# A change to a kernel

A Trainium2 kernel in raw Bass. Each change is traced through the code before it is run; then its result is given, and at the end why.

## The inputs

From the reference program:

~~~python
D_MODEL = 1024
BATCH = 1
SEQ = 128
DEPTH = 2
DEC_BATCH = 1
DEC_SEQ = 512
PAST_LEN = 128
GRID_W = 64
N_BRANCH = 4
BRANCH_W = 256
CONV_W = 3
GQA_HEADS = 4
GQA_KV_HEADS = 2
GQA_GROUP = GQA_HEADS // GQA_KV_HEADS
GQA_HEAD_DIM = 64
RET_HEADS = 4
RET_KEY_DIM = 64
RET_VAL_DIM = 64
RET_CHUNK = 128
DIFF_HEADS = 4
DIFF_HEAD_DIM = 32
Q_BLOCK = 128
ROPE_THETA = 10000.0
EPS = 1e-6
GQA_Q_W = GQA_HEADS * GQA_HEAD_DIM
GQA_KV_W = GQA_KV_HEADS * GQA_HEAD_DIM
RET_QK_W = RET_HEADS * RET_KEY_DIM
RET_V_W = RET_HEADS * RET_VAL_DIM
DIFF_QK_W = DIFF_HEADS * 2 * DIFF_HEAD_DIM
DIFF_V_W = DIFF_HEADS * 2 * DIFF_HEAD_DIM
IN_WIDTHS = (
    BRANCH_W, BRANCH_W, BRANCH_W, BRANCH_W,
    GQA_Q_W, GQA_KV_W, GQA_KV_W, BRANCH_W,
    RET_QK_W, RET_QK_W, RET_V_W, BRANCH_W,
    DIFF_QK_W, DIFF_QK_W, DIFF_V_W, BRANCH_W,
)
IN_W = sum(IN_WIDTHS)
kernel_name = "hybrid_prefix_diffusion_step"
~~~

The reference program's inputs, by name, type and shape:

~~~text
x_prompt: float32 [1, 128, 1024]
x_sample: float32 [1, 512, 1024]
cache_gqa_k: float32 [1, 2, 128, 2, 64]
cache_gqa_v: float32 [1, 2, 128, 2, 64]
cache_diff_k: float32 [1, 2, 128, 4, 2, 32]
cache_diff_v: float32 [1, 2, 128, 4, 64]
state_ret: float32 [1, 2, 2, 4, 64, 64]
c: float32 [1, 1024]
c_ctx: float32 [1024]
w_ada: float32 [2, 1024, 3072]
b_ada: float32 [2, 3072]
norm_gain: float32 [2, 1024]
w_in: float32 [2, 1024, 3840]
conv_w: float32 [2, 3, 256]
gqa_q_gain: float32 [2, 64]
gqa_k_gain: float32 [2, 64]
ret_decay: float32 [2, 2, 4]
diff_lambda: float32 [2, 4, 32]
diff_norm_gain: float32 [2, 64]
w_branch: float32 [2, 4, 256, 1024]
w_mgate: float32 [2, 1024, 4096]
w_out: float32 [2, 1024, 1024]
final_gain: float32 [1024]
~~~

## The kernel

This version passes the check below. Parts that the changes do not touch are left out, as marked.

~~~python
import math
from contextlib import ExitStack
import concourse.bass as bass
import concourse.mybir as mybir
from concourse.alu_op_type import AluOpType as ALU
ACT = mybir.ActivationFunctionType
AX = mybir.AxisListType
F32 = mybir.dt.float32
F32R = mybir.dt.float32r
P = 128
DM = 1024
KT = DM // P
DEPTH = 2
NT = 5
TOK = NT * P
HALF = TOK // 2
GRID_W = 64
RAW = 2
EARLY = 4
CW = 256
WK = KT + 2
EPS = 1e-6
KEYS = 5 * P
CTX_KEYS = 5
O_SCALE = 2.0 ** -30
LAMBDA_INIT = [0.8 - 0.6 * math.exp(-0.3 * l) for l in range(DEPTH)]
A_BG, A_CG, A_IN, A_GATE = 0, 256, 512, 768
B_Q, B_KV, B_GATE = 1024, 1280, 1536
C_Q, C_K, C_V, C_GATE = 1792, 2048, 2304, 2560
D_Q, D_K, D_V, D_GATE = 2816, 3072, 3328, 3584
R_GAIN, R_BADA, R_CONV, R_CTX, R_C, R_END = 0, 16, 64, 76, 84, 92
C_ID, C_ONE, C_RF, C_GF, C_RB, C_GB, C_POS, C_HALF, C_END = 0, 128, 256, 384, 512, 640, 768, 772, 780
ROPE_B, ROPE_D = 4 * 2 * 64, 4 * 2 * 32
class Step:
    def __init__(self, kind, l=0, br="", t=0, h=0, n=0, kt=0, what="", part=0, comps=(), src="", col=0, branch=None,
                 c=0, blk=0, half=0, j=0, pi=0, dest="", b=0, k=0, q=0, of=None):
        self.of = of
        self.kind, self.l, self.br, self.t, self.h, self.n, self.kt = kind, l, br, t, h, n, kt
        self.what, self.part, self.comps, self.src, self.col, self.branch = what, part, comps, src, col, branch
        self.c, self.blk, self.half, self.j, self.pi, self.dest, self.b, self.k, self.q = c, blk, half, j, pi, dest, b, k, q
def spread(main, side):
    out, at = [], 0
    for i, m in enumerate(main):
        out += m
        upto = (i + 1) * len(side) // len(main)
        for s in side[at:upto]:
            out += s
        at = upto
    return out
def staged(rows):
    n = max(g for g, _, _ in rows) + 1
    out = [[] for _ in range(n)]
    for g, _, steps in sorted(rows, key=lambda r: (r[0], r[1])):
        out[g] += steps
    return out
def key_groups(l, br):
    rows = []
    for i, kt in enumerate([0, CTX_KEYS, 1, 2, 3, 4]):
        rows.append((i, 5, [Step("cat", l=l, br=br, what="k", kt=kt)]))
        rows.append((i + 1, 0, [Step("turn", l=l, br=br, what="k", kt=kt)]))
    return staged(rows)
# ... lines 62 to 105 left out
        rows.append((g + 3, 7, [Step("onorm", l=l, br="C", t=t, part=0)]))
        rows.append((g + 3, 8, [Step("onorm", l=l, br="C", t=t, part=1)]))
        rows.append((g + 4, 0, [Step("yturn", l=l, br="C", t=t)]))
        g += 2
    return staged(rows)
def make_plan():
    plan = []
    n_chunk = [0]
    def chunk(l, src, col, branch=None):
        c = Step("load", l=l, n=n_chunk[0], src=src, col=col, branch=branch)
        n_chunk[0] += 1
        return c
    def pieces(c):
        return [Step("split", l=c.l, n=c.n, part=i, of=c) for i in range(4 if c.branch is None else 5)]
    early = [Step("asplit", l=0, c=c, q=1) for c in range(8)]
    later = [(0, c) for c in range(8, 12)] + [(1, c) for c in range(12)]
    for l in range(DEPTH):
        phases = []
        def tok(src, col, dest):
            c = chunk(l, src, col)
            return c, [[Step("ztok", l=l, n=c.n, t=t, dest=dest)] for t in range(NT)]
        def feat(col, dest):
            c = chunk(l, "w_in", col)
            return c, [[Step("zfeat", l=l, n=c.n, blk=b, half=h, dest=dest)] for b in range(2) for h in range(2)]
        def gates(i, pi, q):
            c = chunk(l, "w_mgate", i * DM + q * CW, branch=i)
            return c, [[Step("gate", l=l, n=c.n, blk=b, half=h),
                        Step("branch", l=l, n=c.n, blk=b, half=h, j=2 * q + b, pi=pi)]
                       for b in range(2) for h in range(2)]
        p1 = [tok("w_in", D_K, "dk"), tok("w_in", D_Q, "dq")]
        pa = [feat(A_CG, "cg"), feat(A_IN, "in")]
# ... lines 137 to 147 left out
        def units(ch):
            out = []
            for c, us in ch:
                for k, u in enumerate(us):
                    out += [[("chunk", c, 2, 1)] * (k == 0) + [Step("pass", l=l, n=c.n, q=0, of=u[0])], [Step("pass", l=l, n=c.n, q=1, of=u[0])], u]
            return out
        def pair(two):
            (ck, _), (cq, _) = two
            k, q = units(two[:1]), units(two[1:])
            k[0][0], q[0] = ("chunk", ck, 1, 1), q[0][1:]
            q[9] = [("chunk", cq, 1, 1)] + q[9]
            kt, qt = ([sum(x[3 * t:3 * t + 3], []) for t in range(NT)] for x in (k, q))
            out = [kt[0]]
            for t in range(NT - 1):
                out += [kt[t + 1], qt[t]]
            return out + [qt[NT - 1]]
# ... lines 164 to 205 left out
        body += flat(m[:9]) + spread(m[9:], key_groups(l, "B") + query_groups(l, "B"))
# ... lines 207 to 226 left out
            if l + 1 < DEPTH:
                body += [Step("scales", l=l + 1)] * (t == 0) + [Step("hstat", l=l + 1, t=t)]
                body += [Step("xout", l=l, t=t)]
            else:
                body += [Step("ynorm", l=l, t=t - 1, part=0)] * (t > 0)
                body += [Step("ynorm", l=l, t=t - 1, part=1)] * (0 < t < NT - 1) + [Step("ystat", l=l, t=t)]
                body += [Step("ynorm", l=l, t=i, part=p) for i, p in ((t - 1, 1), (t, 0), (t, 1))] * (t == NT - 1)
        plan += body
    chunks = [e[1] for e in plan if isinstance(e, tuple)]
    nxt = {c.n: d for c, d in zip(chunks, chunks[1:])}
    out, due, passes = [], [], 0
    for e in plan:
        if isinstance(e, tuple):
            _, c, delay, gap = e
            if later and (c.branch in (1, 2) or (c.src == "w_in" and C_Q <= c.col < D_Q)):
                l, a = later.pop(0)
                load = Step("asplit", l=l, c=a)
                due += [(passes + delay + 1, load), (passes + delay + 5, Step("ada", l=l, c=a, of=load)),
                        (passes + delay + 7, Step("adat", l=l, c=a))]
            if c.n in nxt:
                due.append((passes + delay, nxt[c.n]))
                due += [(passes + delay + gap * i, p) for i, p in enumerate(pieces(nxt[c.n]))]
            continue
        out.append(e)
        if e.kind == "pass":
            passes += 1
            out += [s for at, s in due if at == passes]
            due = [(at, s) for at, s in due if at > passes]
    assert not later and not due
    return number(out)
def number(plan):
    n = dict.fromkeys(("big", "big_act", "out", "bk", "tg", "tp", "hturn", "to", "sc", "maps", "exps", "rscore",
                       "adat", "pieces", "raw", "pow", "es", "head", "comb", "cat", "hstat", "ysplit", "msplit", "mod",
                       "qturn", "kdecay", "qdecay", "ada", "asplit", "vec", "bkd"), 0)
    raw_total = [0] * EARLY
    chunk_used = {}
    pieces_of, es_turn, head_to, qslot_sc, last_big = {}, {}, {}, {}, {}
    raws, comb_of, v_tiles = {}, {}, {}
    for s in plan:
        k = s.kind
        s.before = dict(n)
        if k in ("load", "asplit"):
            s.raw = n["raw"]
            s.slot = s.raw % (EARLY if k == "asplit" and s.q == 1 else RAW)
            s.last = raws.get(s.slot)
            raws[s.slot] = s
            raw_total[s.slot] += 32 if k == "load" and s.branch is not None else 16
            s.raw_target = raw_total[s.slot]
            n["raw"] += 1
            if k == "asplit":
                s.a = n["asplit"]
                n["asplit"] += 1
        if k == "split":
            s.rows = (2 * s.part, 2 * s.part + 2)
            s.used = chunk_used.get(s.n - 2)
            n["pieces"] += 1
            s.of.last_piece = s.piece = n["pieces"]
            pieces_of[s.n] = n["pieces"]
        if k == "ada":
            s.a = n["ada"]
            n["ada"] += 1
            assert s.of.a == s.a
        if k in ("ztok", "zfeat", "gate", "out"):
            s.big = n["big"]
            s.bank = s.big % 2
            s.pieces = pieces_of[s.n]
            s.bank_free = last_big.get(s.bank)
            n["big"] += 1
            chunk_used[s.n] = (n["big"], chunk_used.get(s.n, (0, 0))[1])
            if k == "out":
                n["out"] += 1
                last_big[s.bank] = ("out", n["out"])
            else:
                n["big_act"] += 1
# ... lines 301 to 311 left out
            else:
                n["bkd"] += 1
        if k == "gate" or (k == "zfeat" and s.dest in ("gate", "agate")):
            s.tg = n["tg"]
            n["tg"] += 1
        if k == "branch":
            s.tg = n["tg"] - 1
            if s.pi == 0:
                n["mod"] = n["tg"]
        if k in ("turn", "pt", "hturn", "rturn"):
            s.tp = n["tp"]
            s.tp_h = n["hturn"]
            n["tp"] += 1
        if k == "hturn":
            n["hturn"] += 1
        if k in ("pv", "oturn", "yturn", "delta", "rout", "adat"):
            s.to = n["to"]
            n["to"] += 1
        if k in ("map", "rscore"):
            s.sc = n["sc"]
            s.sc_exp, s.sc_sm = n["exps"], n["rscore"]
            n["sc"] += 1
            if k == "map":
                s.map = n["maps"]
                n["maps"] += 1
                s.exp = n["exps"]
                n["exps"] += len(s.comps)
                s.es = n["es"]
                n["es"] += len(s.comps)
                assert all(s.es + c < 4 or s.es + c - 4 in es_turn for c in range(len(s.comps)))
                s.e_free = [es_turn.get(s.es + c - 4, 0) for c in range(len(s.comps))]
# ... lines 343 to 396 left out
        if s.kind in ("oturn", "rout"):
# ... lines 398 to 408 left out
        if s.kind in ("hstat", "ystat"):
# ... lines 410 to 413 left out
def build(nc, t_in, t_out, x_mid, gate_rows):
    plan = make_plan()
    ctx = ExitStack()
    with ctx:
        def sb(name, shape, dt=F32):
            return ctx.enter_context(nc.sbuf_tensor(name, shape, dt))
        def bank(name, cols=512):
            return ctx.enter_context(nc.psum_tensor(name, [P, cols], F32))
        def sem(name):
            return ctx.enter_context(nc.semaphore(name))
        h_hi = sb("h_hi", [P, KT, TOK], F32R)
        h_lo = sb("h_lo", [P, KT, TOK], F32R)
        w_raw = sb("w_raw", [P, RAW, WK, CW])
        w_hi = sb("w_hi", [P, 2, WK, CW], F32R)
        w_lo = sb("w_lo", [P, 2, WK, CW], F32R)
        merged = sb("merged", [P, KT, TOK])
        za = sb("za", [P, NT, 512])
        zv = sb("zv", [P, NT + 1, 256])
        k_stack = sb("k_stack", [P, 8, 6 * P], F32R)
        q_stack = sb("q_stack", [P, 2, 4, P], F32R)
        work = sb("work", [P, 4 * TOK + 2 * TOK + 1024])
        y_hi = sb("y_hi", [P, 2, TOK], F32R)
        y_lo = sb("y_lo", [P, 2, TOK], F32R)
        gy = sb("gy", [P, 2, TOK])
        tg = sb("tg", [P, 2, HALF])
        ra = sb("ra", [P, 512])
        rb = sb("rb", [P, 512])
        ada_rows = sb("ada_rows", [P, CW])
        o_s = sb("o_s", [P, 2, 256])
        cst = sb("cst", [P, 256])
        small = sb("small", [P, C_END - C_HALF])
        mask = sb("mask", [P, DEPTH, 4, P])
        rope_b = sb("rope_b", [P, 4, 2, 64])
        rope_d = sb("rope_d", [P, 4, 2, 32])
        cols = sb("cols", [P, R_END])
        cond_w = sb("cond_w", [P, 2 * KT + 32])
        mod = sb("mod", [P, DEPTH, 24, 2])
        gs = sb("gs", [P, KT, 2])
        qk_gain = sb("qk_gain", [P, DEPTH, 2, 64])
        d_gain = sb("d_gain", [P, DEPTH, 64])
        neg_lam = sb("neg_lam", [P, DEPTH])
        lg = sb("lg", [P, DEPTH, 2, 4])
        dq = sb("dq", [P, DEPTH, 4, 2])
        dk = sb("dk", [P, DEPTH, 4, 2])
# ... lines 458 to 465 left out
        e_sum = sb("e_sum", [P, 8])
        e_inv = sb("e_inv", [P, 2, 4, 2])
        ratio = sb("ratio", [P, 4])
        ident, ones = cst[:, 0:P], cst[:, P:2 * P]
        E, PT, CAT = 0, 4 * TOK, 6 * TOK
        catb = work[:, CAT:CAT + 1024]
        x_res = [za[:, 0:2, :].rearrange("p a b -> p (a b)"), za[:, 2:4, :].rearrange("p a b -> p (a b)"),
                 zv[:, 0:4, :].rearrange("p a b -> p (a b)"), work[:, E:E + 1024],
                 work[:, E + 1024:E + 2048]]
        gate_bc = work[:, PT:PT + 2048].rearrange("p (c n) -> p c n", c=2)
        final_gain = merged[:, 0:2, :].rearrange("p a b -> p (a b)")[:, 0:DM]
        mflat = merged[:, :, :].rearrange("p a b -> p (a b)")
        x_scaled = lambda l, t: mflat[:, (t % 2) * DM:(t % 2 + 1) * DM] if l else x_res[t]
        def raw_slot(i):
            return w_raw[:, i, 0:KT, :] if i < RAW else mflat[:, KT * CW * (i - RAW):KT * CW * (i - RAW + 1)].rearrange("p (k n) -> p k n", k=KT)
        def raw_rows(s):
            a, b = s.rows
            return raw_slot(s.of.slot)[:, a:b, :] if b <= KT else w_raw[:, s.of.slot, a:b, :]
        hf = [mflat[:, 2 * DM:3 * DM], mflat[:, 3 * DM:4 * DM]]
        squares = mflat[:, 4 * DM:5 * DM]
        cond = cond_w[:, 0:2 * KT].rearrange("p (k c) -> p k c", c=2)
        o_fm = rb[:, 256:512]
        gflat = gy[:, :, :].rearrange("p a b -> p (a b)")
        table, tanh_c = gflat[:, 0:P], gflat[:, P:P + 2 * KT]
        shape_c = work[:, PT:PT + C_HALF - C_RF]
        rel, pos = shape_c[:, 0:4 * P].rearrange("p (a n) -> p a n", a=4), shape_c[:, 4 * P:4 * P + 4]
        decay = work[:, PT + 5 * P:PT + 9 * P]
        neg_half = small[:, 0:8]
        rt = work[:, E:E + 1024].rearrange("p (k n) -> p k n", k=8)
        states = work[:, E + 1024:E + 2048].rearrange("p (c h n) -> p c h n", c=4, h=4)
        ctx_state = work[:, E + 2048:E + 2304].rearrange("p (h n) -> p h n", h=4)
        kdec = work[:, PT:PT + 512].rearrange("p (h a n) -> p h a n", h=4, a=2)
        smask = work[:, PT + 512:PT + 1024].rearrange("p (h n) -> p h n", h=4)
        G = [bank("G0"), bank("G1")]
        BK = bank("BK")
        S = bank("S", 1024)
        TP = bank("TP", 1024)
        TO = bank("TO")
        raw_in = [sem(f"raw_in{i}") for i in range(EARLY)]
        small_in = sem("small_in")
        tables_in, cols_ready, tanh_done, cond_ready = sem("tables_in"), sem("cols_ready"), sem("tanh_done"), sem("cond_ready")
        ada_used = sem("ada_used")
        mask_exp, mask_done = sem("mask_exp"), sem("mask_done")
        params_in, consts_in, cache_in = sem("params_in"), sem("consts_in"), sem("cache_in")
        x_in, xr_in = [sem(f"x_in{t}") for t in range(NT)], sem("xr_in")
        state_in, gain_in = sem("state_in"), sem("gain_in")
        hi_done, lo_done = sem("hi_done"), sem("lo_done")
        big_done, big_evac, out_evac = sem("big_done"), sem("big_evac"), sem("out_evac")
        bk_done, bk_evac, tg_used = sem("bk_done"), sem("bk_evac"), sem("tg_used")
        tp_done, tp_evac, h_half = sem("tp_done"), sem("tp_evac"), sem("h_half")
        to_done, to_evac = sem("to_done"), sem("to_evac")
        sc_done, max_ready, exp_done, sm_done, comb_done = sem("sc_done"), sem("max_ready"), sem("exp_done"), sem("sm_done"), sem("comb_done")
        cat_hi, cat_lo = sem("cat_hi"), sem("cat_lo")
        pow_ask, pow_done = sem("pow_ask"), sem("pow_done")
        sq_done, xs_done = sem("sq_done"), sem("xs_done")
        hh_done, hl_done = sem("hh_done"), sem("hl_done")
        y_ready, yh_done, yl_done = sem("y_ready"), sem("yh_done"), sem("yl_done")
# ... lines 523 to 545 left out
        def raw_chunk(s):
            w = t_in["w_ada" if s.kind == "asplit" else s.src][s.l]
            col = s.c * CW if s.kind == "asplit" else s.col
            return w[:, col:col + CW].rearrange("(k p) c -> p k c", p=P)
        block = ctx.enter_context(nc.Block())
        @block.sync
        def _(sp):
            sp.dma_start(table[R_CTX:R_C, :], t_in["c_ctx"].rearrange("(r c) -> r c", c=P)).then_inc(tables_in, 16)
            sp.dma_start(table[R_C:R_END, :], t_in["c"].rearrange("b (r c) -> (b r) c", c=P)).then_inc(tables_in, 16)
            sp.dma_start(cst[:, :], t_in["consts"][:, 0:256]).then_inc(tables_in, 16)
            sp.dma_start(table[R_GAIN:R_BADA, :], t_in["norm_gain"].rearrange("l (r c) -> (l r) c", c=P)).then_inc(tables_in, 16)
            sp.dma_start(table[R_BADA:R_CONV, :], t_in["b_ada"].rearrange("l (r c) -> (l r) c", c=P)).then_inc(tables_in, 16)
            sp.dma_start(table[R_CONV:R_CTX, :], t_in["conv_w"].rearrange("l k (r c) -> (l k r) c", c=P)).then_inc(tables_in, 16)
            sp.dma_start(small[:, :], t_in["consts"][:, C_HALF:C_END]).then_inc(small_in, 16)
            for s in plan:
                if s.kind in ("load", "asplit"):
                    if s.last and s.last.kind == "load":
                        sp.wait_ge(lo_done, s.last.last_piece)
                    elif s.last:
                        sp.wait_ge(ada_used, s.last.a + 1)
                    sp.dma_start(raw_slot(s.slot), raw_chunk(s)).then_inc(raw_in[s.slot], 16)
                    if s.kind == "load" and s.branch is not None:
                        q = (s.col % DM)
                        sp.dma_start(w_raw[:, s.slot, KT:WK, :],
                                     t_in["w_branch"][s.l, s.branch][:, q:q + CW].rearrange("(k p) c -> p k c", p=P)
                                     ).then_inc(raw_in[s.slot], 16)
                if s.kind == "ynorm":
                    sp.wait_ge(x_new, 2 * s.t + s.part + 1)
                    half = slice(512 * s.part, 512 * s.part + 512)
                    sp.dma_start(y_tile(s.t)[:, half], x_res[s.t][:, half]).then_inc(y_stored, 16)
            sp.wait_ge(y_stored, 32 * NT)
        @block.gpsimd
        def _(pool):
            for t in range(2):
                pool.dma_start(x_res[t], x_tile(0, t)).then_inc(x_in[t], 16)
# ... lines 581 to 583 left out
            for s in plan:
                if s.kind == "hstat":
                    if s.t == 0:
                        if s.l > 0:
                            pool.wait_ge(to_done, s.before["to"])
                        pool.dma_start(kc[:, :], t_in["cache_diff_k"][0, s.l].rearrange("t h c d -> t (h c d)")).then_inc(cache_in, 16)
                        pool.dma_start(zv[:, NT, :], t_in["cache_diff_v"][0, s.l].rearrange("t h d -> t (h d)")).then_inc(cache_in, 16)
                if s.kind == "ztok" and s.t == 0:
                    if s.dest in ("dk", "dv"):
# ... lines 593 to 597 left out
                    if s.dest == "bkv":
                        pool.wait_ge(to_done, s.before["to"])
                        pool.wait_ge(cat_lo, s.before["cat"])
                        pool.dma_start(kc[:, 0:P], t_in["cache_gqa_k"][0, s.l].rearrange("t h d -> t (h d)")).then_inc(cache_in, 16)
                        pool.dma_start(zv[:, NT, 0:P], t_in["cache_gqa_v"][0, s.l].rearrange("t h d -> t (h d)")).then_inc(cache_in, 16)
                        pool.wait_ge(big_evac, s.before["big_act"] + 1)
                        pool.dma_start(t_out["gqa_v"][0, s.l].rearrange("t h d -> t (h d)"), zv[:, 0, 0:P]).then_inc(cache_out, 16)
                    if s.dest == "ck":
                        pool.wait_ge(tp_done, s.before["tp"])
                        for d, (c, p0) in enumerate([(0, 0), (3, 64)]):
                            pool.dma_start(states[p0:p0 + 64, c, :, :], t_in["state_ret"][0, s.l, d].rearrange("h k v -> k h v")).then_inc(state_in, 16)
                if s.kind == "vec" and s.br == "B":
                    if s.part == 0:
                        pool.wait_ge(pow_ask, s.pow)
                        pool.tensor_tensor(rs[:, 0:6], st[:, 0:6], neg_half[:, 0:6], ALU.pow).then_inc(pow_done, 1)
                    elif s.t == 0:
                        pool.wait_ge(vec_done, vec_index[(s.l, "B", 0)])
                        pool.dma_start(t_out["gqa_k"][0, s.l].rearrange("t h d -> t (h d)"), za[:, 0, 256:384]).then_inc(cache_out, 16)
                if s.kind == "hstat":
                    pool.wait_ge(pow_ask, s.pow)
                    pool.tensor_tensor(rs[:, s.t:s.t + 1], st[:, s.t:s.t + 1], neg_half[:, 0:1], ALU.pow).then_inc(pow_done, 1)
                if s.kind == "onorm" and s.part == 0:
                    pool.wait_ge(pow_ask, s.pow)
                    pool.tensor_tensor(rs[:, 0:4], st[:, 0:4], neg_half[:, 0:4], ALU.pow).then_inc(pow_done, 1)
                if s.kind == "delta" and s.t == 0:
                    pool.wait_ge(to_evac, s.to + 1)
                    for d in range(2):
                        pool.dma_start(t_out["state"][0, s.l, d].rearrange("h k v -> k h v"), ctx_state[64 * d:64 * d + 64, :, :]).then_inc(cache_out, 16)
                if s.kind == "gate_out":
                    pool.wait_ge(to_evac, s.before["to"])
                    pool.wait_ge(tp_evac, s.before["tp"])
                    pool.wait_ge(cache_out, 16 * 6 * (s.l + 1))
                    for c in range(2):
                        pool.dma_start(gate_rows[s.l, c].rearrange("(k p) -> p k", p=P), mod[:, s.l, 2 * KT:3 * KT, c],
                                       allow_slow_non_contiguous=True).then_inc(gate_out, 16)
                if s.kind == "xload":
                    pool.wait_ge(big_done, s.before["big"])
# ... lines 635 to 641 left out
                if s.kind == "msplit" and s.t == NT - 1 and s.l == DEPTH - 1:
                    pool.wait_ge(ml_done, NT * (s.l + 1))
                    pool.wait_ge(mh_done, NT * (s.l + 1))
                    pool.dma_start(final_gain, t_in["final_gain"].partition_broadcast(P)).then_inc(gain_in, 16)
                if s.kind == "ystat":
                    pool.wait_ge(pow_ask, s.pow)
                    pool.tensor_tensor(rs[:, s.t:s.t + 1], st[:, s.t:s.t + 1], neg_half[:, 0:1], ALU.pow).then_inc(pow_done, 1)
                if s.kind == "xout":
                    pool.wait_ge(x_added, 4 * NT * s.l + 3 * NT + s.t + 1)
# ... lines 651 to 669 left out
        def cat_source(s):
            if s.what == "k":
                return kc[:, :] if s.kt == 0 else za[:, 0 if s.kt == CTX_KEYS else s.kt, 256:512]
            return za[:, s.t, 128 * s.part:128 * s.part + 128] if s.br == "D" else za[:, s.t, 0:256]
        def cat_tile(s):
            return s.t if s.what == "q" else 0 if s.kt == CTX_KEYS else s.kt
        def e_slot(i):
            return work[:, E + (i % 4) * TOK:E + (i % 4 + 1) * TOK]
        def p_slot(i):
            return work[:, PT + (i % 2) * TOK:PT + (i % 2 + 1) * TOK]
        def y_source(br):
            return merged[:, 2:4, :] if br == "A" else gy[:, :, :]
        A_SLOT = {"bg": 0, "cg": 2, "in": 4, "agate": 6}
        @block.scalar
        def _(act):
            steps = [0]
            def after(ins):
                steps[0] += 1
                ins.then_inc(act_step, 1)
                act.wait_ge(act_step, steps[0])
# ... lines 690 to 700 left out
            for s in plan:
# ... lines 702 to 834 left out
                elif k == "pt":
                    n = P if s.t == 0 else TOK
                    act.wait_ge(tp_done, s.tp + 1)
                    if s.pt_free:
                        act.wait_ge(to_done, s.pt_free)
                    nc.scalar.activation(p_slot(s.head)[:, 0:n], TP[:, 0:n], ACT.Copy).then_inc(tp_evac, 1)
                elif k == "rturn":
                    act.wait_ge(to_done, s.before["to"])
                    act.wait_ge(tp_done, s.tp + 1)
                    nc.scalar.activation(rt, TP[:, :].rearrange("p (k n) -> p k n", k=8), ACT.Copy).then_inc(tp_evac, 1)
                elif k == "ysplit":
                    if s.br == "A":
                        act.wait_ge(y_ready, 2 * (s.l + 1))
                    else:
                        act.wait_ge(to_evac, s.before["to"])
                    act.wait_ge(bk_done, s.before["bk"])
                    nc.scalar.activation(y_hi[:, :, :], y_source(s.br), ACT.Copy).then_inc(yh_done, 1)
# ... lines 852 to 857 left out
        def _(dve):
            steps = [0]
            def after(*ins):
                for i in ins:
                    i.then_inc(dve_step, 1)
                steps[0] += len(ins)
                dve.wait_ge(dve_step, steps[0])
            V = nc.vector
            def ask_rstd(s, src, m, width, scratch, eps=EPS):
                after(V.tensor_tensor(scratch, src, src, ALU.mult))
                dve.wait_ge(pow_done, s.pow - 1)
                after(V.tensor_reduce(msq[:, 0:m], scratch, AX.X, ALU.add))
                V.tensor_scalar(st[:, 0:m], msq[:, 0:m], 1.0 / width, eps, ALU.mult, ALU.add).then_inc(pow_ask, 1)
            after(V.memset(cond_w[:, :], 0.0))
            dve.wait_ge(setup_pe, 1)
            V.tensor_copy(cols[:, :], TP[:, 0:R_END]).then_inc(cols_ready, 1)
            dve.wait_ge(tanh_done, 1)
            dve.wait_ge(cols_ready, 1)
            both = cond.rearrange("p k c -> p c k")
            after(V.scalar_tensor_tensor(out=both, in0=tanh_c.rearrange("p (c k) -> p c k", c=2), scalar=1.0,
                                         in1=cols[:, R_CTX:R_END].rearrange("p (c k) -> p c k", c=2), op0=ALU.add, op1=ALU.mult))
            V.tensor_scalar(cond, cond, 0.5, None, ALU.mult).then_inc(cond_ready, 1)
            lgf = lg[:, :, :, :].rearrange("p l a h -> p (l a h)")
            lam = rb[:, 0:256].rearrange("p (l a b d) -> p l a b d", l=DEPTH, a=2, b=2)
            for s in plan:
                k = s.kind
                if k == "decays":
# ... lines 885 to 887 left out
                    after(V.tensor_tensor(ra[:, 0:16], ra[:, 0:16], lgf, ALU.max),
                          V.tensor_tensor(ra[:, 64:192].rearrange("p (l a d) -> p l a d", l=DEPTH, a=2), lam[:, :, :, 0, :], lam[:, :, :, 1, :], ALU.mult))
                    V.tensor_reduce(msq[:, 0:4], ra[:, 64:192].rearrange("p (l d) -> p l d", l=4), AX.X, ALU.add).then_inc(setup_dve, 1)
                    V.tensor_scalar(qk_gain[:, :, 0, :], qk_gain[:, :, 0, :], 64 ** -0.5, None, ALU.mult)
                    for l in range(DEPTH):
# ... lines 893 to 900 left out
                elif k == "mask":
# ... lines 902 to 904 left out
                    after(V.tensor_tensor(f, f, rel[:, 1, :], ALU.mult), V.tensor_tensor(b, b, rel[:, 3, :], ALU.mult))
                    V.tensor_tensor(mask[:, s.l, s.h, :], f, b, ALU.add).then_inc(mask_done, 1)
                if k == "split":
                    a, b = s.rows
                    dve.wait_ge(hi_done, s.piece)
                    V.tensor_tensor(w_lo[:, s.n % 2, a:b, :], raw_rows(s), w_hi[:, s.n % 2, a:b, :].bitcast(F32), ALU.subtract).then_inc(lo_done, 1)
                if k == "ada":
                    dve.wait_ge(ada_used, s.a + 1)
                    dve.wait_ge(to_done, s.before["to"])
                    V.tensor_copy(ada_rows[:, :], BK[:, 0:CW]).then_inc(bk_evac, 1)
                elif k == "adat":
                    dve.wait_ge(to_done, s.to + 1)
                    b0 = R_BADA + 24 * s.l + 2 * s.c
                    m = mod[:, s.l, 2 * s.c:2 * s.c + 2, :]
                    after(V.tensor_reduce(m, TO[:, 0:2 * P].rearrange("p (b j r) -> p b r j", b=2, j=4)[:, :, 0:2, :], AX.X, ALU.add))
                    V.tensor_tensor(m, m, cols[:, b0:b0 + 2].unsqueeze(2).broadcast_to([P, 2, 2]), ALU.add).then_inc(to_evac, 1)
                elif k == "scales":
                    dve.wait_ge(to_evac, s.before["to"])
                    if s.l == 0:
                        dve.wait_ge(ada_used, s.before["ada"])
                    if s.l > 0:
                        dve.wait_ge(hh_done, NT * s.l)
                    V.scalar_tensor_tensor(out=gs[:, :, :], in0=mod[:, s.l, KT:2 * KT, :], scalar=1.0,
                                           in1=cols[:, R_GAIN + KT * s.l:R_GAIN + KT * (s.l + 1)].unsqueeze(2).broadcast_to([P, KT, 2]),
                                           op0=ALU.add, op1=ALU.mult).then_inc(mod_done, 1)
                elif k == "hstat":
                    dve.wait_ge(pow_done, s.pow - 1)
                    if s.l == 0:
                        dve.wait_ge(sq_done, s.t + 1)
                    else:
                        dve.wait_ge(sq_done, 4 * NT * s.l + s.t + 1)
                        after(V.tensor_reduce(ssum[:, s.t:s.t + 1], qsum[:, s.t, :], AX.X, ALU.add))
                    V.tensor_scalar(st[:, s.t:s.t + 1], ssum[:, s.t:s.t + 1], 1.0 / DM, EPS, ALU.mult, ALU.add).then_inc(pow_ask, 1)
                elif k == "xscale":
                    dve.wait_ge(pow_done, s.pow)
                    if s.l > 0 and s.xs_free:
                        dve.wait_ge(tp_done, s.xs_free)
                    if s.l > 0:
                        dve.wait_ge(ml_done, NT * s.l)
                        dve.wait_ge(mh_done, NT * s.l)
                    V.tensor_scalar(x_scaled(s.l, s.t), x_res[s.t], rs[:, s.t:s.t + 1], None, ALU.mult).then_inc(xs_done, 1)
                elif k == "hturn":
                    dve.wait_ge(tp_done, s.tp + 1)
# ... lines 948 to 966 left out
                elif k == "branch":
# ... lines 968 to 971 left out
                    if s.pi == 0:
                        if s.j == 0 and s.half == 0:
                            dve.wait_ge(yh_done, s.before["ysplit"])
                        V.scalar_tensor_tensor(out=merged[:, s.j, half], in0=t_, scalar=1.0, in1=BK[:, 0:HALF], op0=ALU.add,
                                               op1=ALU.mult).then_inc(tg_used, 1)
                    else:
# ... lines 978 to 980 left out
                        dve.wait_ge(tg_used, s.tg)
                        V.tensor_tensor(merged[:, s.j, half], merged[:, s.j, half], t_, ALU.add).then_inc(tg_used, 1)
                elif k == "conv":
                    dve.wait_ge(big_evac, s.before["big_act"])
# ... lines 985 to 1001 left out
                elif k == "ysplit":
                    dve.wait_ge(yh_done, s.before["ysplit"] + 1)
                    V.tensor_tensor(y_lo[:, :, :], y_source(s.br), y_hi[:, :, :].bitcast(F32), ALU.subtract).then_inc(yl_done, 1)
                elif k == "vec":
# ... lines 1006 to 1157 left out
                elif k == "ystat":
                    dve.wait_ge(pow_done, s.pow - 1)
                    dve.wait_ge(sq_done, 4 * NT * DEPTH + s.t + 1)
                    after(V.tensor_reduce(ssum[:, s.t:s.t + 1], qsum[:, s.t, :], AX.X, ALU.add))
                    V.tensor_scalar(st[:, s.t:s.t + 1], ssum[:, s.t:s.t + 1], 1.0 / DM, EPS, ALU.mult, ALU.add).then_inc(pow_ask, 1)
                elif k == "ynorm":
                    dve.wait_ge(pow_done, s.pow)
                    dve.wait_ge(gain_in, 16)
                    half = slice(512 * s.part, 512 * s.part + 512)
# ... lines 1167 to 1169 left out
        def _(pe):
            mm = nc.tensor.matmul
            def tp_free(s):
                if s.tp:
                    pe.wait_ge(tp_evac, s.tp)
                if s.tp_h:
                    pe.wait_ge(h_half, s.tp_h)
# ... lines 1177 to 1179 left out
            for s in plan:
                k = s.kind
                if k in ("pass", "ztok", "zfeat", "gate", "out"):
# ... lines 1183 to 1194 left out
                    w = s.n % 2
                    pe.wait_ge(hi_done, s.pieces)
                    token = s.kind in ("ztok", "out")
                    g = G[s.bank]
# ... lines 1199 to 1206 left out
                    if i == 2:
                        pe.wait_ge(lo_done, s.pieces)
                    for kt in range(KT):
                        first, last = i == 0 and kt == 0, i == 2 and kt == KT - 1
# ... lines 1211 to 1216 left out
                if k == "branch":
                    if s.bk_evac:
                        pe.wait_ge(bk_evac, s.bk_evac)
                    if s.bk_tg:
                        pe.wait_ge(tg_used, s.bk_tg)
                    pe.wait_ge(yl_done, s.before["ysplit"])
                    half = slice(s.half * HALF, (s.half + 1) * HALF)
                    c = slice(s.blk * P, (s.blk + 1) * P)
# ... lines 1225 to 1229 left out
                if k == "ada":
                    if s.bk_evac:
                        pe.wait_ge(bk_evac, s.bk_evac)
                    if s.bk_tg:
                        pe.wait_ge(tg_used, s.bk_tg)
                    pe.wait_ge(raw_in[s.of.slot], s.of.raw_target)
                    raw = raw_slot(s.of.slot)
                    for kt in range(KT):
                        r = 32 * (kt % 4)
                        ins = mm(BK[r:r + 32, 0:CW], cond_w[:, 2 * kt:2 * kt + 32], raw[:, kt, :], start=kt < 4, stop=kt >= 4, tile_position=(0, r))
                    ins.then_inc(ada_used, 1)
                elif k == "adat":
                    if s.to:
                        pe.wait_ge(to_evac, s.to)
                    pe.wait_ge(bk_evac, s.before["bkd"])
                    for b in range(2):
                        ins = nc.tensor.transpose(TO[:, b * P:(b + 1) * P], ada_rows[:, b * P:(b + 1) * P], ident)
                    ins.then_inc(to_done, 1)
                elif k == "hturn":
                    tp_free(s)
                    pe.wait_ge(xs_done, s.l * NT + s.t + 1)
                    for kt in range(KT):
                        ins = nc.tensor.transpose(TP[:, kt * P:(kt + 1) * P], x_scaled(s.l, s.t)[:, kt * P:(kt + 1) * P], ident)
                    ins.then_inc(tp_done, 1)
                elif k == "turn":
                    tp_free(s)
                    pe.wait_ge(cat_lo, s.cat)
                    for i in range(8 if (s.what, s.br) == ("k", "D") else 4):
                        ins = nc.tensor.transpose(TP[:, i * P:(i + 1) * P], catb[:, i * P:(i + 1) * P], ident)
                    ins.then_inc(tp_done, 1)
                elif k == "map":
                    if s.sc_exp:
                        pe.wait_ge(exp_done, s.sc_exp)
                    if s.sc_sm:
                        pe.wait_ge(sm_done, s.sc_sm)
                    pe.wait_ge(tp_evac, s.q_need)
                    for i, comp in enumerate(s.comps):
# ... lines 1267 to 1270 left out
                        for out, keys in outs:
                            if s.br == "D":
                                ins = mm(out, q_stack[:, s.qs % 2, (2 * s.h + comp) % 4, :], k_stack[:, 2 * s.h + comp, keys], start=True, stop=True)
                            else:
                                mm(out, q_stack[:, s.qs % 2, s.h, :], k_stack[:, 2 * (s.h // 2) + 1, keys], start=True, stop=False)
                                ins = mm(out, q_stack[:, s.qs % 2, s.h, :], k_stack[:, 2 * (s.h // 2), keys], start=False, stop=True)
                    ins.then_inc(sc_done, 1)
                elif k == "pt":
                    tp_free(s)
# ... lines 1280 to 1283 left out
                elif k == "pv":
                    if s.to:
                        pe.wait_ge(to_evac, s.to)
                    pe.wait_ge(tp_evac, s.tp_need)
                    pe.wait_ge(big_evac, s.v_need)
# ... lines 1289 to 1291 left out
                    for i, vt in enumerate(tiles):
                        for c in range(2):
                            v = 64 * (s.h - 1 + c) if s.br == "D" else 64 * (s.h // 2)
                            ins = mm(TO[64 * c:64 * c + 64, 0:P], zv[:, vt, v:v + 64], p_slot(s.head + c)[:, i * P:(i + 1) * P],
                                     start=i == 0, stop=i == len(tiles) - 1, tile_position=(0, 64 * c))
                    ins.then_inc(to_done, 1)
                elif k == "oturn":
                    pe.wait_ge(to_evac, s.to)
                    for b in range(2):
                        ins = nc.tensor.transpose(TO[:, b * P:(b + 1) * P], o_fm[:, b * P:(b + 1) * P], ident)
                    ins.then_inc(to_done, 1)
                elif k == "yturn":
                    pe.wait_ge(to_evac, s.to)
                    pe.wait_ge(onorm_done, on_index[(s.l, s.br, s.t)])
                    for b in range(2):
                        ins = nc.tensor.transpose(TO[:, b * P:(b + 1) * P], o_s[:, s.t % 2, b * P:(b + 1) * P], ident)
                    ins.then_inc(to_done, 1)
                elif k == "delta":
                    pe.wait_ge(to_evac, s.to)
                    pe.wait_ge(kdec_done, NT * s.l + s.t + 1)
                    for h in range(4):
                        ins = mm(TO[:, 64 * h:64 * h + 64], kdec[:, h, :, :].rearrange("p a n -> p (a n)"), zv[:, s.t, 64 * h:64 * h + 64],
                                 start=True, stop=True)
                    ins.then_inc(to_done, 1)
                elif k == "rturn":
                    tp_free(s)
# ... lines 1318 to 1322 left out
                elif k == "rscore":
# ... lines 1324 to 1328 left out
                    for h in range(4):
                        r = slice(64 * (h % 2), 64 * (h % 2) + 64)
                        at = 512 * (h % 2) + P * (h // 2)
                        ins = mm(S[:, at:at + P], rt[r, 6 + h // 2, :], rt[r, 4 + h // 2, :], start=True, stop=True)
                    ins.then_inc(sc_done, 1)
                elif k == "rout":
                    pe.wait_ge(to_evac, s.to)
# ... lines 1336 to 1343 left out
INS = ["x_prompt", "x_sample", "cache_gqa_k", "cache_gqa_v", "cache_diff_k", "cache_diff_v", "state_ret", "c", "c_ctx",
       "w_ada", "b_ada", "norm_gain", "w_in", "conv_w", "gqa_q_gain", "gqa_k_gain", "ret_decay", "diff_lambda",
       "diff_norm_gain", "w_branch", "w_mgate", "w_out", "final_gain"]
OUTS = [("y_prompt", (1, P, DM)), ("y_sample", (1, 4 * P, DM)), ("gqa_k", (1, DEPTH, P, 2, 64)), ("gqa_v", (1, DEPTH, P, 2, 64)),
# ... lines 1348 to 1368 left out
def kernel(**inputs):
# ... lines 1370 to 1375 left out
    t_in = {n: nc.dram_tensor("in_" + n, a.shape, F32, kind="ExternalInput").ap() for n, a in arrays.items()}
    t_out = {n: nc.dram_tensor("out_" + n, shape, F32, kind="ExternalOutput").ap() for n, shape in OUTS}
    x_mid = nc.dram_tensor("x_mid", (NT * P, DM), F32, kind="Internal").ap()
    gate_rows = nc.dram_tensor("gate_rows", (DEPTH, 2, DM), F32, kind="Internal").ap()
# ... lines 1380 to 1383 left out
~~~

## The check

Each version is built for the chip and then run in the instruction-level simulator with its race detector on. The run must end, and the outputs must be finite and agree with the reference within bounds. A version can fail by a data race, a semaphore race, a deadlock, NaN or inf, wrong values, a read of memory that it has not written, or a refusal by the build. The simulator fills memory that was never written with NaN and refuses most reads of bytes that still belong to an earlier tile. The race detector takes semaphore waits and drains, with what follows from them, as order. Queue order serves between TensorE's matmuls and transposes, except in the row-tile case below; on another engine it does not order a compute instruction's write after an earlier compute instruction's read, whatever the distance. It also counts as data races, when nothing orders them, two engines on one PSUM bank and 32-partition quadrant, reads included; two matmuls from different row tiles of one tiling mode into one bank and quadrant; and two Pool instructions in which different Q7 cores both read or both write the same 16 partitions, the cores being counted from each operand's start partition. A wait on an engine's compute instruction covers its earlier compute instructions. Most reads of SBUF or PSUM bytes last written under another tensor's name are refused, padding included.

## Change 1, to the kernel above

~~~diff
--- before.py
+++ after.py
@@ -118,7 +118,7 @@
     def pieces(c):
         return [Step("split", l=c.l, n=c.n, part=i, of=c) for i in range(4 if c.branch is None else 5)]
     early = [Step("asplit", l=0, c=c, q=1) for c in range(8)]
-    later = [(0, c) for c in range(8, 12)] + [(1, c) for c in range(12)]
+    later = [(l, g, kh) for l, g in ((0, 4), (0, 5), (1, 0), (1, 1), (1, 2), (1, 3), (1, 4), (1, 5)) for kh in range(2)]
     for l in range(DEPTH):
         phases = []
         def tok(src, col, dest):
@@ -239,10 +239,11 @@
         if isinstance(e, tuple):
             _, c, delay, gap = e
             if later and (c.branch in (1, 2) or (c.src == "w_in" and C_Q <= c.col < D_Q)):
-                l, a = later.pop(0)
-                load = Step("asplit", l=l, c=a)
-                due += [(passes + delay + 1, load), (passes + delay + 5, Step("ada", l=l, c=a, of=load)),
-                        (passes + delay + 7, Step("adat", l=l, c=a))]
+                l, a, kh = later.pop(0)
+                load = Step("asplit", l=l, c=a, half=kh)
+                due.append((passes + delay + 1, load))
+                due += [(passes + delay + 3 + i, Step("adav", l=l, c=a, half=kh, part=i, of=load)) for i in range(4)]
+                due += [(passes + delay + 8, Step("adas", l=l, c=a))] * kh
             if c.n in nxt:
                 due.append((passes + delay, nxt[c.n]))
                 due += [(passes + delay + gap * i, p) for i, p in enumerate(pieces(nxt[c.n]))]
@@ -256,7 +257,7 @@
     return number(out)
 def number(plan):
     n = dict.fromkeys(("big", "big_act", "out", "bk", "tg", "tp", "hturn", "to", "sc", "maps", "exps", "rscore",
-                       "adat", "pieces", "raw", "pow", "es", "head", "comb", "cat", "hstat", "ysplit", "msplit", "mod",
+                       "adat", "adav", "adas", "pieces", "raw", "pow", "es", "head", "comb", "cat", "hstat", "ysplit", "msplit", "mod",
                        "qturn", "kdecay", "qdecay", "ada", "asplit", "vec", "bkd"), 0)
     raw_total = [0] * EARLY
     chunk_used = {}
@@ -282,6 +283,11 @@
             n["pieces"] += 1
             s.of.last_piece = s.piece = n["pieces"]
             pieces_of[s.n] = n["pieces"]
+        if k == "adav":
+            n["adav"] += 2
+            s.of.last_use = n["adav"]
+        if k == "adas":
+            n["adas"] += 1
         if k == "ada":
             s.a = n["ada"]
             n["ada"] += 1
@@ -324,7 +330,7 @@
             n["tp"] += 1
         if k == "hturn":
             n["hturn"] += 1
-        if k in ("pv", "oturn", "yturn", "delta", "rout", "adat"):
+        if k in ("pv", "oturn", "yturn", "delta", "rout", "adat", "adas"):
             s.to = n["to"]
             n["to"] += 1
         if k in ("map", "rscore"):
@@ -429,7 +435,9 @@
         merged = sb("merged", [P, KT, TOK])
         za = sb("za", [P, NT, 512])
         zv = sb("zv", [P, NT + 1, 256])
+        k_at = nc.sbuf_base
         k_stack = sb("k_stack", [P, 8, 6 * P], F32R)
+        ada_sum = nc.alloc_sbuf_tensor_at("ada_sum", [P, 2, 512], F32, offset=k_at + 4 * 6 * P * 4)
         q_stack = sb("q_stack", [P, 2, 4, P], F32R)
         work = sb("work", [P, 4 * TOK + 2 * TOK + 1024])
         y_hi = sb("y_hi", [P, 2, TOK], F32R)
@@ -478,6 +486,8 @@
         x_scaled = lambda l, t: mflat[:, (t % 2) * DM:(t % 2 + 1) * DM] if l else x_res[t]
         def raw_slot(i):
             return w_raw[:, i, 0:KT, :] if i < RAW else mflat[:, KT * CW * (i - RAW):KT * CW * (i - RAW + 1)].rearrange("p (k n) -> p k n", k=KT)
+        def ada_half(s):
+            return raw_slot(s.slot).rearrange("p (a b) n -> p a (b n)", b=2)
         def raw_rows(s):
             a, b = s.rows
             return raw_slot(s.of.slot)[:, a:b, :] if b <= KT else w_raw[:, s.of.slot, a:b, :]
@@ -504,7 +514,7 @@
         raw_in = [sem(f"raw_in{i}") for i in range(EARLY)]
         small_in = sem("small_in")
         tables_in, cols_ready, tanh_done, cond_ready = sem("tables_in"), sem("cols_ready"), sem("tanh_done"), sem("cond_ready")
-        ada_used = sem("ada_used")
+        ada_used, ada_added = sem("ada_used"), sem("ada_added")
         mask_exp, mask_done = sem("mask_exp"), sem("mask_done")
         params_in, consts_in, cache_in = sem("params_in"), sem("consts_in"), sem("cache_in")
         x_in, xr_in = [sem(f"x_in{t}") for t in range(NT)], sem("xr_in")
@@ -561,8 +571,14 @@
                 if s.kind in ("load", "asplit"):
                     if s.last and s.last.kind == "load":
                         sp.wait_ge(lo_done, s.last.last_piece)
+                    elif s.last and s.last.q == 1:
+                        sp.wait_ge(ada_used, s.last.a + 1)
                     elif s.last:
-                        sp.wait_ge(ada_used, s.last.a + 1)
+                        sp.wait_ge(ada_added, s.last.last_use)
+                    if s.kind == "asplit" and s.q == 0:
+                        sp.dma_start(ada_half(s), t_in["w_ada"][s.l][4 * P * s.half:4 * P * (s.half + 1), 512 * s.c:512 * s.c + 512]
+                                     .rearrange("(k p) c -> p k c", p=P)).then_inc(raw_in[s.slot], 16)
+                        continue
                     sp.dma_start(raw_slot(s.slot), raw_chunk(s)).then_inc(raw_in[s.slot], 16)
                     if s.kind == "load" and s.branch is not None:
                         q = (s.col % DM)
@@ -918,6 +934,26 @@
                     m = mod[:, s.l, 2 * s.c:2 * s.c + 2, :]
                     after(V.tensor_reduce(m, TO[:, 0:2 * P].rearrange("p (b j r) -> p b r j", b=2, j=4)[:, :, 0:2, :], AX.X, ALU.add))
                     V.tensor_tensor(m, m, cols[:, b0:b0 + 2].unsqueeze(2).broadcast_to([P, 2, 2]), ALU.add).then_inc(to_evac, 1)
+                elif k == "adav":
+                    dve.wait_ge(raw_in[s.of.slot], s.of.raw_target)
+                    if s.half == 0 and s.part == 0:
+                        dve.wait_ge(to_done, s.before["to"])
+                        dve.wait_ge(sc_done, s.before["sc"])
+                    elif s.before["adav"]:
+                        dve.wait_ge(ada_added, s.before["adav"])
+                    row = ada_half(s.of)[:, s.part, :]
+                    for c in range(2):
+                        w = cond[:, 4 * s.half + s.part, c:c + 1]
+                        if s.half == 0 and s.part == 0:
+                            V.tensor_scalar(ada_sum[:, c, :], row, w, None, ALU.mult).then_inc(ada_added, 1)
+                        else:
+                            V.scalar_tensor_tensor(out=ada_sum[:, c, :], in0=row, scalar=w, in1=ada_sum[:, c, :],
+                                                   op0=ALU.mult, op1=ALU.add).then_inc(ada_added, 1)
+                elif k == "adas":
+                    dve.wait_ge(to_done, s.to + 1)
+                    b0 = R_BADA + 24 * s.l + 4 * s.c
+                    V.tensor_tensor(mod[:, s.l, 4 * s.c:4 * s.c + 4, :], TO[:, 0:8].rearrange("p (b c) -> p b c", c=2),
+                                    cols[:, b0:b0 + 4].unsqueeze(2).broadcast_to([P, 4, 2]), ALU.add).then_inc(to_evac, 1)
                 elif k == "scales":
                     dve.wait_ge(to_evac, s.before["to"])
                     if s.l == 0:
@@ -1245,6 +1281,12 @@
                     for b in range(2):
                         ins = nc.tensor.transpose(TO[:, b * P:(b + 1) * P], ada_rows[:, b * P:(b + 1) * P], ident)
                     ins.then_inc(to_done, 1)
+                elif k == "adas":
+                    pe.wait_ge(to_evac, s.to)
+                    pe.wait_ge(ada_added, s.before["adav"])
+                    for i in range(8):
+                        ins = mm(TO[:, i:i + 1], ada_sum[:, i % 2, P * (i // 2):P * (i // 2 + 1)], ones[:, 0:1], start=True, stop=True)
+                    ins.then_inc(to_done, 1)
                 elif k == "hturn":
                     tp_free(s)
                     pe.wait_ge(xs_done, s.l * NT + s.t + 1)
~~~

### Trace

1. The diff, hunk by hunk.
 - `later` becomes 16 triples (layer, 512-column group, K half).
 - Each pop now schedules one load, four `adav` steps at +3..+6, and one `adas` at +8 when `kh` is 1.
 - `number` counts `adav` by 2 and `adas` by 1, and sets `last_use`. `adas` joins the users of TO.
 - `ada_sum` [P,2,512] F32 is placed inside `k_stack`.
 - `ada_half` views a raw slot as [P,4,512].
 - Semaphore `ada_added` is new.
 - SP's slot wait and DMA change for q == 0.
 - DVE gets `adav` and `adas`; PE gets `adas` on TO[:, 0:8].

2. Does the list still cover everything in time? Groups 4 and 5 of layer 0 are columns 2048..3071, blocks 16..23, which the old c=8..11 covered. Layer 1 has groups 0..5. That makes 8 groups times 2 = 16 pops, as before (4+12). The trigger takes four C chunks (columns 1792, 2048, 2304, 2560) and four gate chunks for each of branches 1 and 2, so 12 per layer. Layer 0 takes (0,4), (0,5), (1,0)..(1,3); layer 1 takes (1,4), (1,5). Blocks 0..15 of layer 1 are thus summed in layer 0, where `scales` needs them. The 12th pop is a layer-0 gate or C chunk. Its `adas` comes one pass later than the old `adat`, with the w_out work still to come. The exact body there is left out.

3. Slot arithmetic. An `asplit` with q=0 has slot = raw % 2, so `raw_slot` is `w_raw[:, i, 0:KT, :]`, [P,8,256]. The rearrangement `(a b) n -> a (b n)` with b=2 is contiguous: strides 256 and 1 over 512 elements. The source is 512 rows by 512 columns, giving [P,4,512]. Shapes agree, and 16 is added to `raw_total`, matching one DMA. The `continue` skips the old DMA and two tests for other kinds, `load` and `ynorm`.

4. Can a slot be overwritten early, or SP wait on a value never reached? For one load the four `adav` steps each add 2 to n, and DVE posts two increments per step (c=0,1). The first load has `last_use` = 8, the second 16, the last 128. Total increments are 16·4·2 = 128. SP waits for `ada_added` ≥ `last_use`, so the slot's last reader has finished. Early loads have q=1 and keep `ada_used` ≥ a+1, with a = 0..7, and eight `ada` steps supply 1..8. Later asplits raise n["asplit"] but have no `ada`, so `assert s.of.a == s.a` holds for the early ones.

5. A cycle through SP? Take a pop at pass T with delay 2 and 8 passes per chunk. The chunk load falls at T+2, asplit at T+3, adav at T+5..T+8, adas at T+10, the next load at T+10, the next asplit at T+11. The next asplit takes the same slot parity as the previous one, and its `last_use` was reached by steps at T+8, earlier in the plan. Every new wait therefore names work earlier in plan order or, for DVE's `adas` on `to_done`, PE's part of the same step. The next group's first adav is at T+13, after adas at T+10. No cycle appears in these lines.

6. Accumulation on DVE. At half 0, part 0, `tensor_scalar` writes both c rows after `to_done` ≥ before["to"] and `sc_done` ≥ before["sc"]. At part 1, before["adav"] is 2 and the wait for `ada_added` ≥ 2 covers both writes. At half 1, part 0 the first group has 8, and waits for 8. The last trip of the first group waits for 14 and takes it to 16. For the second group's overwrite, before["to"] includes the previous `adas`, and PE ran that after `ada_added` ≥ 16. That orders both the PE reads and the DVE's own earlier reads before the new write.

7. Is `cond` ordered with its new DVE reader? It is written by DVE with `cond_ready`. Many `after(...)` waits on `dve_step` follow before the first adav (the `adat` step alone has one), and a wait on a later DVE instruction covers earlier ones. The scalar is `cond[:, 4*half+part, c:c+1]`, a [P,1] operand, and the row holds K rows (4·half+part)·128+p: the same pairing as the old `cond_w[:, 2*kt...]` with `raw[:, kt, :]`. Both SBUF inputs start at partition 0, so the quadrant hazard in the Trainium skill's VectorE page does not arise.

8. The aliasing. `k_stack` rows are 768·4 = 3072 bytes; offset 4·3072 = 12288, and `ada_sum` is 4096 bytes, covering index 4 and the first 1024 bytes of index 5. Branch B's map reads 2*(h//2)+1 ≤ 3, and its key turn makes four blocks; only D uses 4..7. C's `rscore` reads `rt`, in `work`. So the collision is with D only.

9. Before the first `ada_sum` write, are D's accesses finished? D's maps read k_stack and post `sc_done`; the wait for before["sc"] covers all maps earlier in the plan. Evacuations into k_stack precede those maps through `tp_evac`. Could a D map come after the first trigger? D is the first pair, and B keys overwrite k_stack 0..3, so D maps must precede B. C reuses `za`, and branch 1 follows B. The full phase order is partly in left-out lines of make_plan and query_groups; the printed pieces give no sign of a later D map.

10. Going back in layer 1: D keys for tiles 0, 5, 1, 2, 3, 4 rewrite every 128-column tile of all eight blocks under `k_stack` before maps read them, so no read finds bytes under `ada_sum`'s name. The evacuation waits `tp_done` of a PE turn issued after the last layer-0 `adas`, and a PE semaphore covers its earlier matmuls. Twelve pops is even, so no partial sum is carried across D's keys.

11. Is k_at right? `nc.sbuf_base` is taken just before `k_stack` is allocated, and printed sizes before it are multiples of 32 bytes. The builder's placement call is not shown in more detail. No space is added.

12. PE `adas`. The wait on `to_evac` ≥ s.to frees TO, and `ada_added` ≥ before["adav"] makes the sums visible. For i = 0: block 0, c=0; i = 3: block 1, c=1; i = 7: block 3, c=1. lhsT is [128,128], rhs `ones[:, 0:1]`, both F32; output [128,1] is the partition sum. Each has start=True. By the Trainium skill's PSUM page that clears bits, not data, so the earlier columns survive.

13. DVE `adas` reads TO[:, 0:8] as (b c), c=2, matching i = 2b+c, after `to_done` ≥ s.to+1. It has one PSUM input and adds `cols[:, b0:b0+4]` with b0 = R_BADA+24l+4c: block 4c+b of the bias. One `to_evac` increment answers one `n["to"]`. `scales` and `gate_out` wait `to_evac` ≥ before["to"], which counts `adas`, so mod's readers stay ordered.

14. Weighing. The riskiest access is the DVE write of `ada_sum` over `k_stack` blocks 4 and 5, closed by `dve.wait_ge(sc_done, s.before["sc"])` and by D's full key rewrite next layer. What remains uncertain is the unseen phase order and the placement call. Counts, shapes and waits agree, so the forecast is that it passes.

Verdict before the run: it passes the check (chance of passing: 81 in 100).

### Result

The version passed the check.

## Why change 1 passed

A near version was refused by the build:

~~~text
AssertionError: ran out of SBUF while allocating tensor cols (dt.float32[128, 92]); need 368B, have 320B (base=229024, top=229344)
  line 1420, in kernel: build(nc, t_in, t_out, x_mid, gate_rows)
  line 455, in build: cols = sb("cols", [P, R_END])
  line 425, in sb: return ctx.enter_context(nc.sbuf_tensor(name, shape, dt))
~~~

From that version to this one:

~~~diff
--- before.py
+++ after.py
@@ -436,5 +436,7 @@
         za = sb("za", [P, NT, 512])
         zv = sb("zv", [P, NT + 1, 256])
+        k_at = nc.sbuf_base
         k_stack = sb("k_stack", [P, 8, 6 * P], F32R)
+        ada_sum = nc.alloc_sbuf_tensor_at("ada_sum", [P, 2, 512], F32, offset=k_at + 4 * 6 * P * 4)
         q_stack = sb("q_stack", [P, 2, 4, P], F32R)
         work = sb("work", [P, 4 * TOK + 2 * TOK + 1024])
@@ -446,5 +448,4 @@
         rb = sb("rb", [P, 512])
         ada_rows = sb("ada_rows", [P, CW])
-        ada_sum = sb("ada_sum", [P, 2, 512])
         o_s = sb("o_s", [P, 2, 256])
         cst = sb("cst", [P, 256])
@@ -938,4 +939,5 @@
                     if s.half == 0 and s.part == 0:
                         dve.wait_ge(to_done, s.before["to"])
+                        dve.wait_ge(sc_done, s.before["sc"])
                     elif s.before["adav"]:
                         dve.wait_ge(ada_added, s.before["adav"])
~~~

The sums need 2·512·4 = 4096 bytes per partition. The near version gave them their own buffer, `ada_sum = sb("ada_sum", [P, 2, 512])`, and the build stopped at `cols`: 368 bytes needed, 320 left. The passing version uses `alloc_sbuf_tensor_at` with `offset=k_at + 4 * 6 * P * 4`. That lies 12288 bytes into `k_stack`, over block 4 and 1024 bytes of block 5, so the 4096 bytes are not allocated again.

The alias is the easiest place to break. In the printed map code, branch B reads k_stack blocks 0 to 3 and only D reads blocks 4 to 7. The DVE's first write of each group waits `dve.wait_ge(sc_done, s.before["sc"])`, so D's earlier map matmuls have finished reading. Later parts wait on `ada_added`. `adas` waits for all sums before it reads them, and the next group's `to_done` wait covers that read. Twelve loads fall in layer 0, an even count, so no half-built group meets layer 1's D keys.

The space rule comes from the message; the ordering rule comes from the check. The near run shows only the lack of space. The alias without its `sc_done` wait was not run.

On a chip. No chip run of this version is shown, and a pass in the simulator leaves that open.

The trace in hindsight. The forecast was right. Steps 8 to 10 decided it, with step 11's remark that no space is added. Recounted: 12 pops in layer 0 and 4 in layer 1; 16·4·2 = 128 increments of `ada_added`; block size 3072 bytes, overlap 3072 + 1024. Step 9 rested on the unseen phase order, and step 11 on the unseen placement call; step 2 left the end of the layer body open. The pass settles for this plan and the check that the placement is accepted and that no race or stale read follows. It does not test what removing the `sc_done` wait would do.

To carry over. When a scratch buffer is laid over part of a live tensor to save SBUF, find which phases touch exactly those bytes, and check that the first overwrite waits for their last reader and that the owner rewrites the bytes before it reads them again.
